# A change to a kernel

A Trainium2 kernel in raw Bass. Each change is traced through the code before it is run; then its result is given, and at the end why.

## The inputs

From the reference program:

~~~python
D_MODEL = 1024
BATCH = 1
SEQ = 256
DEPTH = 1
MIX_WIDTH = D_MODEL
ATT_HEADS = 8
ATT_HEAD_DIM = 64
ATT_W = ATT_HEADS * ATT_HEAD_DIM
ROPE_DIM = ATT_HEAD_DIM // 4
ROPE_THETA = 500000.0
MOBA_BLOCK = 256
MOBA_TOPK = 3
Q_BLOCK = 64
MLSTM_HEADS = 4
MLSTM_QK_DIM = 64
MLSTM_V_DIM = 128
ML_QK_W = MLSTM_HEADS * MLSTM_QK_DIM
ML_V_W = MLSTM_HEADS * MLSTM_V_DIM
MLSTM_CHUNK = 64
D_FF = 4 * D_MODEL
EPS = 1e-6
IN_SPLITS = (ATT_W, ATT_W, ATT_W, ML_QK_W, ML_QK_W, ML_V_W, ML_V_W, MLSTM_HEADS, MLSTM_HEADS)
IN_WIDTH = 3 * ATT_W + 2 * ML_QK_W + 2 * ML_V_W + 2 * MLSTM_HEADS
DEPTH_2 = 2
ATTN_HEADS = 4
HEAD_DIM = 64
ATTN_W = ATTN_HEADS * 2 * HEAD_DIM
ROT_DIM = HEAD_DIM // 4
Q_BLOCK_2 = 128
CONV_W = 512
CONV_K = 31
D_FF_2 = ((int(math.ceil(8 * D_MODEL / 3)) + 255) // 256) * 256
N_BRANCH = 2
Q_OFF = 0
K_OFF = Q_OFF + ATTN_W
V_OFF = K_OFF + ATTN_W
C_OFF = V_OFF + ATTN_W
G_OFF = C_OFF + 2 * CONV_W
N_IN = G_OFF + N_BRANCH * D_MODEL
N_MOD = 6
def setup_inputs(seed=0):
    out = dict(first_inputs(seed))
    for name, value in second_inputs(seed + 1).items():
        if name != "x":
            out[name + "_2"] = value
    return out
def setup_inputs(seed=0):
    import zlib
    import numpy as np
    out = dict(_drawn_inputs(seed))
    spreads = {}
    factors = {'b_igate': 28.357,
     'g_mlstm_out': 3.505,
     'g_mix_post': 3.405,
     'g_mlp_pre': 4.018,
     'g_mlp_post': 4.231,
     'ada_b_2': 3.423,
     'norm1_g_2': 8.0,
     'lambda_q1_2': 6.925,
     'lambda_k1_2': 5.012,
     'subln_g_2': 38.71,
     'dw_conv_b_2': 25.402,
     'conv_ln_g_2': 45.947,
     'conv_ln_b_2': 43.769,
     'norm2_g_2': 8.0,
     'final_g_2': 32.152,
     'lambda_q2_2': 2.698}
    for name, (base, spread) in spreads.items():
        noise = np.random.default_rng([zlib.crc32(name.encode()), seed]).standard_normal(out[name].shape)
        drawn = base * np.exp(spread * noise) if base else spread * noise
        out[name] = __import__('jax').numpy.asarray(drawn.astype(out[name].dtype))
    for name, factor in factors.items():
        out[name] = (out[name] * factor).astype(out[name].dtype)
    return out
~~~

## The kernel

This version passes the check below. Parts that the changes do not touch are left out, as marked.

~~~python
from contextlib import ExitStack
import numpy as np
import concourse.bass as bass
from concourse import mybir
F32 = mybir.dt.float32
F32R = mybir.dt.float32r
I32 = mybir.dt.int32
ALU = mybir.AluOpType
ACT = mybir.ActivationFunctionType
AX = mybir.AxisListType
P = 128
S = 256
TT = S // P
D = 1024
KD = D // P
GF = 512
GT = GF // P
CK = 4
RING = 3
LEAD = 2
EPS = 1e-6
EPS_SUB = 1e-5
QK = 64
# ... lines 24 to 29 stand in the diff
TAPS = 31
WARM = 4
MH = 4
F0 = 32
LAYERS = 2
MODS = 48
ADA_W = D
ADA_T = ADA_W // P
ADA_GROUPS = MODS // ADA_T
ADA_RING = 3
ADA_P = KD
LAMBDA_INIT = [0.8 - 0.6 * float(np.exp(-0.3 * l)) for l in range(LAYERS)]
MAGIC = 1.5 * 2.0 ** 23
TWO_PI = (6.28125, 0.0019350051879882812, 3.0199157663446332e-07)
# ... lines 44 to 50 stand in the diff
    i = np.arange(P)
    c[:, C_ID:C_ID + P] = np.eye(P)
    half = QK // 8
    freq = 500000.0 ** (-np.arange(0, 2 * half, 2, dtype=np.float32) / np.float32(2 * half))
    for p in range(P):
        d = p % QK
        if d < half:
            c[p + half, C_ROT + p] = -1.0
        elif d < 2 * half:
            c[p - half, C_ROT + p] = 1.0
        if d < 2 * half:
            c[p, C_FREQ] = freq[d % half]
    c[:, C_ONE:C_ONE + P] = 1.0
# ... lines 64 to 73 stand in the diff
        self.n = {}
    def __call__(self, name, by=1):
        self.n[name] = self.n.get(name, 0) + by
        return self.n[name]
    def seen(self, name):
        return self.n.get(name, 0)
class Own:
    def __init__(self, eng, sem, steps):
        self.eng, self.sem, self.steps, self.n, self.last = eng, sem, steps, Tally(), None
    def __call__(self, ins, name=None, value=None):
# ... lines 84 to 87 left out
    def settle(self):
        self.eng.wait_ge(self.sem(self.last[0]), self.last[1])
def plan(t):
    chunks, groups = [], {}
    def group(name, w, cols, tiles, start=0):
        _, ids = groups.setdefault(name, (len(groups), []))
        for k in range(start, tiles, CK):
            nk = min(CK, tiles - k)
# ... lines 96 to 127 left out
def two_blocks(nc, t, consts, out):
    chunks, groups = plan(t)
# ... lines 130 to 147 left out
    for l in range(LAYERS):
        srcs += [(("norm1", l), t["norm1_g_2"][l], KD), (("norm2", l), t["norm2_g_2"][l], KD), (("subln", l), t["subln_g_2"][l], 1),
                 (("convb", l), t["dw_conv_b_2"][l], GT), (("lng", l), t["conv_ln_g_2"][l], GT), (("lnb", l), t["conv_ln_b_2"][l], GT)]
# ... lines 151 to 154 left out
    NMOD = LAYERS * MODS
    landed, count = [], [0] * RING
    for c, (nk, parts) in enumerate(chunks):
        count[c % RING] += 16 * len(parts)
        landed.append(count[c % RING])
    whole = [False] * NCH
    for name, (_, ids) in groups.items():
        for c in ids:
            whole[c] = len(name) == 3 and name[1] in ("attn", "conv")
    splits = list(np.cumsum([not w for w in whole]))
    with ExitStack() as ctx:
        def sb(name, shape, dt=F32, on=ctx):
            return on.enter_context(nc.sbuf_tensor(name, shape, dt))
        def ps(name, shape):
            return ctx.enter_context(nc.psum_tensor(name, shape, F32))
        sems = {}
        def sem(name):
# ... lines 172 to 177 stand in the diff
        raw = sb("raw", [P, RING, CK, GF])
        hi = sb("hi", [P, RING, CK, GF], F32R)
        lo = sb("lo", [P, RING, CK, GF], F32R)
        ada_raw = sb("ada_raw", [P, ADA_RING, ADA_W])
        ada_acc = sb("ada_acc", [P, 2, ADA_W])
        cst = sb("cst", [P, C_ALL])
        x = sb("x", [P, KD, S])
        act_hi = sb("act_hi", [P, KD, S], F32R)
        act_lo = sb("act_lo", [P, KD, S], F32R)
        hf = sb("hf", [P, 4, S])
        sq = sb("sq", [P, KD, S])
        rstd = sb("rstd", [P, 2, S])
# ... lines 190 to 193 left out
        convw = sb("convw", [P, LAYERS * GT, TAPS])
        ca = sb("ca", [P, 2, KD])
        cols = sb("cols", [P, 40])
        small = sb("small", [P, 24])
        nlam = sb("nlam", [P, LAYERS])
        mixA = ExitStack()
        qk1 = sb("qk1", [P, KD, S], on=mixA)
        v1 = sb("v1", [P, TT, GF], on=mixA)
        early = ExitStack()
        xin = sb("xin", [P, TT, D], on=early)
        early.close()
        mqk = sb("mqk", [P, 4, S], on=mixA)
        mv = sb("mv", [P, TT, GF], on=mixA)
        mo = sb("mo", [P, 4, S], on=mixA)
        wg = sb("wg", [P, KD, F0 + MH], on=mixA)
        att = ExitStack()
        att_hi = sb("att_hi", [P, 4, S], F32R, on=att)
        att_lo = sb("att_lo", [P, 4, S], F32R, on=att)
        att.close()
        hng = sb("hng", [P, KD, S], on=mixA)
        gbias = sb("gbias", [F0 + MH, 1], on=mixA)
        gate = sb("gate", [4, 8, S], on=mixA)
        acol = sb("acol", [P, TT, 4], on=mixA)
        start = ExitStack()
        rows = sb("rows", [P, P], on=start)
        adab = sb("adab", [P, P], on=start)
# ... lines 220 to 235 stand in the diff
        v2 = sb("v2", [P, TT, GF], on=mixB)
        gates = sb("gates", [P, 16, S], on=mixB)
        cu = sb("cu", [P, GT, S + TAPS - 1], on=mixB)
        cacc = sb("cacc", [P, GT, S], on=mixB)
        csq = sb("csq", [P, GT, S], on=mixB)
        on = sb("on", [P, GT, S], on=mixB)
# ... lines 242 to 247 left out
        outt = sb("outt", [P, TT, D], on=last)
# ... lines 249 to 252 left out
        ident = cst[:, C_ID:C_ID + P]
        rot = cst[:, C_ROT:C_ROT + P]
        ones = cst[:, C_ONE:C_ONE + P]
# ... lines 256 to 258 left out
        def banks(name):
            g = groups[name][0]
            return mm[:, 2 * (g % 2):2 * (g % 2) + 2, :]
        def tile_of(src, f):
            return src[:, f // 2, (f % 2) * S:(f % 2) * S + S]
# ... lines 264 to 277 stand in the diff
            sp.dma_start(cst[:, 0:C_ADD], consts[:, 0:C_ADD]).then_inc(sem("squares_loaded"), 16)
            for half in range(2):
                f = slice(half * D // 2, (half + 1) * D // 2)
                for tt in range(TT):
                    sp.dma_start(xin[:, tt, f], t["x"][0, tt * P:tt * P + P, f]).then_inc(sem(f"x_loaded{half}"), 16)
# ... lines 283 to 285 left out
            for c, (nk, parts) in enumerate(chunks):
# ... lines 287 to 293 left out
                if c >= RING:
                    if whole[c - RING]:
                        sp.wait_ge(sem("mm_done"), c - RING + 1)
                    else:
                        sp.wait_ge(sem("lo_done"), int(splits[c - RING]))
                if c == 2:
                    sp.dma_start(cst[:, C_ADD:], consts[:, C_ADD:]).then_inc(sem("const_loaded"), 16)
                for at, w, src in parts:
                    sp.dma_start(raw[:, c % RING, 0:nk, at:at + w], src).then_inc(sem(f"raw_loaded{c % RING}"), 16)
            for i in range(4):
                kh, tt = i // TT, i % TT
                sp.wait_ge(sem(f"out_ready{kh}"), tt + 1)
                f = slice(kh * GF, kh * GF + GF)
                sp.dma_start(out[0, tt * P:tt * P + P, f], outt[:, tt, f]).then_inc(sem("stored"), 16)
            sp.wait_ge(sem("stored"), 64)
        @block.tensor
        def _(pe):
            n = Tally()
            def bank(i):
                used = n.seen(f"bank{i}")
                n(f"bank{i}")
                if used:
                    pe.wait_ge(sem(f"bank{i}_free"), used)
                return pa if i == "a" else pv[i]
            def full(ins, i):
                ins.then_inc(sem(f"bank{i}_full"), 1)
                filled(i)
            def wait(name, by=1):
                pe.wait_ge(sem(name), n(name, by))
# ... lines 323 to 327 left out
            def tile_products(b0, slot, kk, k, tiles, acts, ends, which=range(3)):
                pairs = products(slot, acts)
                for f in tiles:
                    o = mm[:, b0 + f // 2, (f % 2) * S:(f % 2) * S + S]
                    fs = slice(f * P, f * P + P)
                    for i, (w, a) in enumerate(pairs):
                        if i in which:
                            ins = pe.matmul(o, w[:, kk, fs], a[:, k, :], start=(k == 0 and i == 0 and f % 2 == 0),
                                            stop=(ends and i == len(pairs) - 1), skip_group_check=True)
                return ins
            def begin(name, j):
                g, ids = groups[name]
                c = ids[j]
                if j == 0 and g >= 2:
                    pe.wait_ge(sem(f"group_free{g % 2}"), g // 2)
                if whole[c]:
                    pe.wait_ge(sem(f"raw_loaded{c % RING}"), landed[c])
                else:
                    pe.wait_ge(sem("lo_done"), int(splits[c]))
            def chunk(name, j, *acts, token_major=False, ready=None, per=1):
                g, ids = groups[name]
# ... lines 349 to 352 left out
                for kk in range(nk):
# ... lines 354 to 360 left out
                    if ready and k % per == 0:
                        wait(ready)
# ... lines 363 to 377 left out
                ins.then_inc(sem("mm_done"), 1)
# ... lines 379 to 408 left out
            def keep_warm():
                if n.seen("bank1"):
                    pe.wait_ge(sem("bank1_free"), n.seen("bank1"))
# ... lines 412 to 419 left out
            def scores(qk, u):
                b = bank(0)
                r = slice(QK * (u % 2), QK * (u % 2) + QK)
                q, k = qk[r, u // 2, :], qk[r, 4 + u // 2, :]
                pe.matmul(b[:, 0:P], q[:, 0:P], k[:, 0:P], start=True, stop=True)
                full(pe.matmul(b[:, P:3 * P], q[:, P:S], k, start=True, stop=True), 0)
            turned = []
            def turn(p):
                wait("probs_ready")
                b = bank(1)
                turned.append(n.seen("bank1"))
                for i in range(3):
                    ins = pe.transpose(b[:, i * P:(i + 1) * P], p[:, i * P:(i + 1) * P], ident)
                full(ins, 1)
            def apply_v(pt, v, f0, width, r0, last):
                pe.wait_ge(sem("bank1_free"), turned.pop(0))
                b = bank(2) if r0 == 0 else pv[2]
                o = b[r0:r0 + width, :]
                pe.matmul(o[:, 0:S], v[:, 0, f0:f0 + width], pt[:, 0:S], start=True, stop=False, skip_group_check=True)
                ins = pe.matmul(o[:, P:S], v[:, 1, f0:f0 + width], pt[:, S:3 * P], start=False, stop=True, skip_group_check=True)
                if last:
                    full(ins, 2)
            def head_squares():
                wait("hsq_ready")
                full(pe.matmul(bank("a")[:, 0:S], ones, sq[:, 0, :], start=True, stop=True), "a")
            pe.wait_ge(sem("squares_loaded"), 16)
            for j in range(4):
                if j % 2 == 0:
                    pe.wait_ge(sem(f"x_loaded{j // 2}"), 16 * TT)
# ... lines 449 to 461 left out
            full(pe.matmul(bank(0)[:], ones[0:1, :], posf[0:1, :], start=True, stop=True), 0)
            keep_warm()
            product(("in", 0), act_hi, act_lo, ready="norm_ready")
            pe.wait_ge(sem("conv_weights_loaded"), 32)
            b = bank(2)
            for i in range(LAYERS * GT):
                ins = pe.transpose(b[:, 32 * i:32 * i + TAPS], cwr[0:TAPS, i // GT, (i % GT) * P:(i % GT + 1) * P], ident[0:TAPS, 0:TAPS])
            full(ins, 2)
            chunk(("in", 1), 0, act_hi, act_lo)
            pe.wait_ge(sem(freed(("in", 0))[0]), freed(("in", 0))[1])
            rope(qk1, "q")
            chunk(("in", 1), 1, act_hi, act_lo)
            pe.wait_ge(sem(freed(("in", 1))[0]), freed(("in", 1))[1])
            rope(qk1, "k")
            chunk(("in", 2), 0, act_hi, act_lo, token_major=True)
            wait("lam_ready")
            full(pe.matmul(bank(2)[:, 0:LAYERS], ones[0:1, :], lams[0:1, 8:8 + LAYERS], start=True, stop=True), 2)
            wait("rope_done", 4)
            scores(qk1, 0)
            pe.wait_ge(sem("gate_weights_loaded"), 64)
            b = bank(2)
# ... lines 483 to 510 stand in the diff
                pe.matmul(b[:, 0:S], k[:, 0:P], q, start=True, stop=True)
                full(pe.matmul(b[:, S:3 * P], k[:, P:S], q[:, P:S], start=True, stop=True), 0)
# ... lines 513 to 536 stand in the diff
                else:
                    sum_squares()
                keep_warm()
            for g in range(8):
                product(("up", g), act_hi, act_lo, ready="norm_ready" if g == 0 else None)
            product(("down", 0), u_hi, u_lo, ready="u_ready", per=4)
# ... lines 543 to 549 left out
            for l in range(LAYERS):
                product((l, "in", 3), act_hi, act_lo, ready="norm_ready")
                for g in (4, 0):
                    product((l, "in", g), act_hi, act_lo)
                chunk((l, "in", 1), 0, act_hi, act_lo)
                pe.wait_ge(sem(freed((l, "in", 0))[0]), freed((l, "in", 0))[1])
                rope(qk2, "q")
                chunk((l, "in", 1), 1, act_hi, act_lo)
                chunk((l, "in", 2), 0, act_hi, act_lo, token_major=True)
                pe.wait_ge(sem(freed((l, "in", 1))[0]), freed((l, "in", 1))[1])
# ... lines 560 to 563 left out
                def heads_out(half, ks):
                    name = (l, "attn", half)
                    g, ids = groups[name]
# ... lines 567 to 572 left out
                    if GT - 1 in ks:
                        ins.then_inc(sem("mm_done"), 1)
# ... lines 575 to 579 left out
                for i in range(UNITS):
# ... lines 581 to 583 left out
                    if i % 2 == 0 and i >= 2:
                        if i == 2:
                            pe.wait_ge(sem(freed((l, "in", 2))[0]), freed((l, "in", 2))[1])
# ... lines 587 to 595 left out
                wait("conv_done", GT)
# ... lines 597 to 619 left out
            def turn_output(kh, to):
                wait("outf_ready", GT)
# ... lines 622 to 644 left out
        def _(act):
            a = Own(act, sem, "act_step")
            n = Tally()
            def wait(name, by=1):
                act.wait_ge(sem(name), n(name, by))
            def full(i):
                wait(f"bank{i}_full")
                return pa if i == "a" else pv[i]
            def split(c):
                if c >= NCH or whole[c]:
                    return
                act.wait_ge(sem(f"raw_loaded{c % RING}"), landed[c])
                if c >= RING:
                    act.wait_ge(sem("mm_done"), c - RING + 1)
                nk = chunks[c][0]
                a(act.activation(hi[:, c % RING, 0:nk, :], raw[:, c % RING, 0:nk, :], ACT.Copy), "hi_done")
# ... lines 661 to 663 left out
            def complete(name):
                act.wait_ge(sem("mm_done"), groups[name][1][-1] + 1)
                return banks(name)
            def evacuate(name, dst, func=ACT.Copy, scale=1.0):
                a(act.activation(dst, complete(name), func, scale=scale), *freed(name))
            loaded = [None]
            def log_tables():
                if loaded[0] != "log":
                    act.preload_act_table_set("natural_log_exp_and_others")
                loaded[0] = "log"
            def exp_tables():
                if loaded[0] != "exp":
                    act.preload_act_table_set("exp_and_others")
                loaded[0] = "exp"
            def other(func):
                loaded[0] = None
                return func
            def rstd_from(width, eps, slot, n=S, i="a"):
                log_tables()
                b = full(i)
                a(act.activation(rstd[:, slot, 0:n], b[:, 0:n], ACT.Ln, scale=1.0 / width, bias=small[:, eps:eps + 1]), f"bank{i}_free")
                a.settle()
                a(act.activation(rstd[:, slot, 0:n], rstd[:, slot, 0:n], ACT.Exp, scale=-0.5), "rstd_ready")
            def squares_of_x(ready="x_ready"):
                log_tables()
                for pair in range(KD // 2):
                    wait(ready)
                    k = slice(2 * pair, 2 * pair + 2)
                    a(act.activation(sq[:, k, :], x[:, k, :], ACT.Square), "sq_ready")
            def squares_late(name):
                log_tables()
                for k in (slice(0, 2), slice(2, 4), slice(4, 6), slice(6, 7), slice(7, 8)):
                    if k.stop < KD:
                        wait("x_ready")
                    else:
                        act.wait_ge(sem(freed(name)[0]), freed(name)[1])
# ... lines 700 to 705 left out
            def high(src, dst, ready, done, scale=1.0):
                wait(ready)
                a(act.activation(dst, src, ACT.Copy, scale=scale), done)
# ... lines 709 to 714 left out
            def take_turned(pt):
                a(act.activation(pt, full(1)[:, 0:3 * P], ACT.Copy), "bank1_free")
# ... lines 717 to 724 left out
            rstd_from(D, 0, 0)
            split(1)
            high_of_norm(lambda k: hng[:, k, :])
            wait("c_loaded")
            a(act.activation(ca[:, 0, :], pcols("c"), ACT.Exp, scale=-1.0), "c_exp_ready")
            wait("lam_dots_ready")
            a(act.activation(lams[0:1, 4:8], lams[0:1, 0:4], ACT.Exp), "lam_exps_ready")
            steps(("in", 0))
            evacuate(("in", 0), qk1[:, 0:4, :])
            split(groups[("in", 1)][1][0] + LEAD)
            wait("angles_ready")
            a(act.activation(tabs[:, :, :], tabs[:, :, :], other(ACT.Sin)), "tables_ready")
            split(groups[("in", 1)][1][1] + LEAD)
            evacuate(("in", 1), qk1[:, 4:8, :])
            log_tables()
            split(groups[("in", 2)][1][0] + LEAD)
            exps(0, sA, pA)
            wait("gates_biased")
            a(act.activation(gate[:, 2, :], gate[:, 1, :], ACT.Abs))
            a.settle()
# ... lines 745 to 758 stand in the diff
                    elif name[1] == 3:
                        evacuate(name, mqk[:, :, :])
                    elif name[1] == 4:
                        evacuate(name, mv[:, :, :])
# ... lines 763 to 789 stand in the diff
                for b in range(2):
                    a(act.activation(sq[:, 2 * b:2 * b + 2, :], src[:, b, :].rearrange("p (a s) -> p a s", a=2), ACT.Square), "sq_ready")
                wait("half_done")
                src = banks((stage, 1))
                for b in range(2):
                    if b:
                        complete((stage, 1))
                    a(act.activation(sq[:, 4 + 2 * b:6 + 2 * b, :], src[:, b, :].rearrange("p (a s) -> p a s", a=2), ACT.Square), "sq_ready")
                rstd_from(D, 0, 0)
            for c in groups[("out", 0)][1][1:] + groups[("out", 1)][1][1:]:
                split(c + LEAD)
            post_norm("out")
            squares_of_x()
            rstd_from(D, 0, 1)
            high_of_norm(lambda k: hf[:, k % 4, :])
            for g in range(8):
                steps(("up", g))
                if g:
                    act.wait_ge(sem("u_ready"), g)
                a(act.activation(sq[:, 0:4, :], complete(("up", g)), ACT.Relu), *freed(("up", g)))
                a.settle()
# ... lines 811 to 816 left out
            for l in range(LAYERS):
# ... lines 818 to 833 left out
                def head_of(h):
                    b = pv[2]
                    act.wait_ge(sem("bank2_full"), heads_at[l * ATTN_HEADS + h])
# ... lines 837 to 898 left out
        def _(pool):
# ... lines 900 to 908 left out
            for r, col, bias in ((0, 3072, "b_igate"), (F0, 3072 + MH, "b_fgate")):
                pool.dma_start(wg[:, :, r:r + MH], t["w_in"][0, :, col:col + MH].rearrange("(k p) f -> p k f", p=P)).then_inc(sem("gate_weights_loaded"), 16)
                pool.dma_start(gbias[r:r + MH, :], t[bias].rearrange("o h -> h o")).then_inc(sem("gate_weights_loaded"), 16)
        @block.vector
        def _(dve):
            v = Own(dve, sem, "dve_step")
            n = Tally()
            def wait(name, by=1):
                dve.wait_ge(sem(name), n(name, by))
            def full(i):
                wait(f"bank{i}_full")
                return pv[i]
            def link(ins, name=None, value=None):
                v(ins, name, value)
                v.settle()
            def split(c):
                if c >= NCH or whole[c]:
                    return
                dve.wait_ge(sem("hi_done"), int(splits[c]))
                nk = chunks[c][0]
                v(dve.tensor_tensor(lo[:, c % RING, 0:nk, :], raw[:, c % RING, 0:nk, :], hi[:, c % RING, 0:nk, :].bitcast(F32),
                                    ALU.subtract), "lo_done")
# ... lines 931 to 935 left out
                link(dve.tensor_tensor(modT[:, mc], full(2)[:, 0:ADA_T], adabT[:, mc], ALU.add), "bank2_free")
# ... lines 937 to 955 left out
            def complete(name):
                dve.wait_ge(sem("mm_done"), groups[name][1][-1] + 1)
                return banks(name)
            def low(src, d_hi, d_lo, hi_done, done, scale=None, shift=None):
                wait(hi_done)
                h = d_hi.bitcast(F32)
                if scale is not None:
                    ins = dve.scalar_tensor_tensor(out=d_lo, in0=src, scalar=scale, in1=h, op0=ALU.mult, op1=ALU.subtract)
                elif shift is not None:
                    ins = dve.scalar_tensor_tensor(out=d_lo, in0=src, scalar=shift, in1=h, op0=ALU.add, op1=ALU.subtract)
                else:
                    ins = dve.tensor_tensor(d_lo, src, h, ALU.subtract)
                v(ins, done)
            def normalise(gain, slot, dst, shift=None):
                wait("rstd_ready")
# ... lines 971 to 983 left out
            def conv_work(l):
                for j, k in [(j, 2 * part + a) for part in range(2) for j in range(TAPS) for a in range(2)]:
# ... lines 986 to 990 left out
                    else:
                        dve.wait_ge(sem(f"conv_step{k}"), v.n.seen(f"conv_step{k}"))
                        v(dve.scalar_tensor_tensor(out=cacc[:, k, :], in0=src, scalar=w, in1=cacc[:, k, :], op0=ALU.mult, op1=ALU.add), name)
                    yield
            def softmax_max(u, s):
# ... lines 996 to 1002 left out
                dve.sem_inc(sem("max_ready"), 1)
# ... lines 1004 to 1026 left out
            for j in range(4):
# ... lines 1028 to 1031 left out
                dve.sem_inc(sem("x_tiles_ready"), 1)
# ... lines 1033 to 1039 left out
            link(dve.tensor_copy(adabT[:], b[:, P:P + NMOD]), "bank0_free")
            dve.sem_inc(sem("c_loaded"), 1)
# ... lines 1042 to 1048 left out
            wait("lam_loaded", 16 * 4 * LAYERS)
# ... lines 1050 to 1055 left out
            v(dve.tensor_scalar(convw[:], full(2)[:, 0:32 * LAYERS * GT].rearrange("p (i j) -> p i j", j=32)[:, :, 0:TAPS], 0.5, None, ALU.mult), "bank2_free")
            wait("lam_exps_ready")
            e = lams[0:1, 4:8].rearrange("o (l c) -> o l c", c=2)
            link(dve.tensor_tensor(lams[0:1, 8:10], e[:, :, 1], e[:, :, 0], ALU.subtract))
            link(dve.tensor_scalar(lams[0:1, 8:9], lams[0:1, 8:9], -LAMBDA_INIT[0], None, ALU.add))
            v(dve.tensor_scalar(lams[0:1, 9:10], lams[0:1, 9:10], -LAMBDA_INIT[1], None, ALU.add), "lam_ready")
            b = full(0)
            dve.wait_ge(sem("const_loaded"), 16)
            link(dve.tensor_scalar(hf[:, 2:4, :], b[:].rearrange("p (a s) -> p a s", a=2), cst[:, C_FREQ:C_FREQ + 1], None, ALU.mult), "bank0_free")
            reduce_angles(0, hf[:, 2, :])
            reduce_angles(1, hf[:, 3, :])
            advance(groups[("in", 1)][1][0])
            wait("tables_ready")
            rope(qk1, 0, "q")
            advance(groups[("in", 1)][1][1])
            rope(qk1, 0, "k")
            advance(groups[("in", 2)][1][0])
            link(dve.tensor_copy(nlam[:], full(2)[:, 0:LAYERS]), "bank2_free")
            def gate_rows():
                wait("softplus_ready")
                link(dve.scalar_tensor_tensor(out=gate[:, 3, :], in0=gate[:, 1, :], scalar=0.0, in1=gate[:, 2, :], op0=ALU.min, op1=ALU.subtract))
                link(dve.tensor_tensor_scan(gate[:, 4, :], gate[:, 3, :], gate[:, 7, :], 0.0, ALU.add, ALU.add))
# ... lines 1078 to 1084 stand in the diff
                r = small[:, 14 + 2 * i:16 + 2 * i]
                link(dve.reciprocal(r, small[:, 6 + 2 * i:8 + 2 * i]))
                v(dve.tensor_scalar(p[:, i, 0:P], p[:, i, 0:P], r[:, 0:1], None, ALU.mult))
                v(dve.tensor_scalar(p[:, i, P:3 * P], p[:, i, P:3 * P], r[:, 1:2], None, ALU.mult), "probs_ready")
            def low_of_heads(h):
                low(hf[:, h % 2, :], att_hi[:, h, :], att_lo[:, h, :], "act_hi_ready", "act_ready")
                v.settle()
            softmax_max(0, sA)
            b = full(2)
            wait("gate_weights_loaded", 64)
            v(dve.tensor_scalar(gate[:, 0, :], b[0:MH, 0:S], gbias[0:MH, :], None, ALU.add))
            v(dve.tensor_scalar(gate[:, 1, :], b[F0:F0 + MH, 0:S], gbias[F0:F0 + MH, :], None, ALU.add), "bank2_free")
# ... lines 1097 to 1105 stand in the diff
                    name, j = todoA[i]
# ... lines 1107 to 1163 stand in the diff
                n("sq_ready", rest)
            def post_norm(stage, gain):
                add_squares(2)
                wait("rstd_ready")
                n("half_done")
                n("sq_ready", 4)
                for pair in range(KD // 2):
                    name = (stage, pair // 2)
                    src = complete(name)
                    for a in range(2):
                        k = 2 * pair + a
                        f = k % GT
                        ins = dve.scalar_tensor_tensor(out=hf[:, f, :], in0=tile_of(src, f), scalar=gain[:, k:k + 1], in1=rstd[:, 0, :],
                                                       op0=ALU.mult, op1=ALU.mult)
                        v(ins, *(freed(name) if f == GT - 1 else ()))
                    v.settle()
                    k, f = slice(2 * pair, 2 * pair + 2), slice(2 * (pair % 2), 2 * (pair % 2) + 2)
                    link(dve.tensor_tensor(x[:, k, :], x[:, k, :], hf[:, f, :], ALU.add), "x_ready")
            for c in groups[("out", 0)][1][1:] + groups[("out", 1)][1][1:]:
# ... lines 1183 to 1186 left out
                steps(("up", g))
# ... lines 1188 to 1193 left out
            def update(name, half, gain):
                src = banks(name)
                for f in range(GT):
# ... lines 1197 to 1207 left out
                    if f % 2 and not (half and f == 3):
                        v.settle()
                        dve.sem_inc(sem("x_ready"), 1)
            for l in range(LAYERS):
# ... lines 1212 to 1274 left out
                link(dve.tensor_scalar(hf[:, 2, :], full(0)[:, 0:S], 1.0 / GF, None, ALU.mult), "bank0_free")
                link(dve.tensor_tensor(cacc[:], cacc[:], hf[:, 2:3, :].to_broadcast([P, GT, S]), ALU.subtract), "centred")
                heads_normed(3)
                wait("rstd_ready")
# ... lines 1279 to 1299 left out
                for g in range(11):
# ... lines 1301 to 1304 left out
                    dve.sem_inc(sem("u_f32_ready"), 1)
# ... lines 1306 to 1309 left out
                for half in range(2):
                    ids = groups[(l, "down", half)][1]
# ... lines 1312 to 1320 left out
            wait("rstd_ready")
# ... lines 1322 to 1346 left out
~~~

## The check

Each version is built for the chip and then run in the instruction-level simulator with its race detector on. The run must end, and the outputs must be finite and agree with the reference within bounds. A version can fail by a data race, a semaphore race, a deadlock, NaN or inf, wrong values, a read of memory that it has not written, or a refusal by the build. The simulator fills memory that was never written with NaN and refuses most reads of bytes that still belong to an earlier tile.

## Change 1, to the kernel above

~~~diff
--- before.py
+++ after.py
@@ -24,6 +24,7 @@
 SCALE = QK ** -0.5
 ATTN_HEADS = 4
 FAR = 3e38
+FAR_EXP = 41.0
 TAPS_AT_IN = (5, 8, 8, 8, 8, 0, 8, 0)
 TAPS_IN_UNIT = (8, 8, 8, 8, 8, 8, 14, 14)
 UNITS = 8
@@ -44,7 +45,7 @@
 PI = float(np.float32(np.pi))
 BEFORE_PI = 3.1415925
 C_ID, C_ROT, C_ONE = 0, P, 2 * P
-C_ADD, C_MUL, C_FREQ = 3 * P, 6 * P, 9 * P
+C_ADD, C_UP, C_FREQ = 3 * P, 6 * P, 9 * P
 C_ALL = 9 * P + 1
 def constants():
     c = np.zeros((P, C_ALL), np.float32)
@@ -64,10 +65,9 @@
     tri = np.where(i[None, :] <= i[:, None], 0.0, -1e30)
     c[:, C_ADD:C_ADD + P] = tri
     c[:, C_ADD + 2 * P:C_ADD + 3 * P] = tri
-    up = (i[:, None] <= i[None, :]).astype(np.float32)
-    c[:, C_MUL:C_MUL + P] = up
-    c[:, C_MUL + P:C_MUL + 2 * P] = 1.0
-    c[:, C_MUL + 2 * P:C_MUL + 3 * P] = up
+    up = np.where(i[:, None] <= i[None, :], 0.0, -1e30)
+    c[:, C_UP:C_UP + P] = up
+    c[:, C_UP + 2 * P:C_UP + 3 * P] = up
     return c
 class Tally:
     def __init__(self):
@@ -172,6 +172,7 @@
             if name not in sems:
                 sems[name] = nc.alloc_semaphore(name)
             return sems[name]
+        gate_rows_dram = nc.dram_tensor("gate_rows_dram", [MH, 2 * S], F32).ap()
         mm = ps("mm", [P, 4, GF])
         pa = ps("pa", [P, GF])
         pv = [ps(f"pv{i}", [P, GF]) for i in range(3)]
@@ -220,16 +221,18 @@
         cwr = sb("cwr", [P, LAYERS, GF], on=start)
         posi = sb("posi", [1, 2 * S], I32, on=start)
         posf = sb("posf", [1, 2 * S], on=start)
+        lamr = sb("lamr", [1, LAYERS * 2, 2, QK], on=start)
+        lamp = sb("lamp", [1, LAYERS * 2, QK], on=start)
         start.close()
         sA = sb("sA", [P, 2, 3 * P], on=mixA)
         pA = sb("pA", [P, 2, 3 * P], on=mixA)
         ptA = sb("ptA", [P, 2, 3 * P], on=mixA)
-        bcA = sb("bcA", [P, 2, 2 * S], on=mixA)
+        bcA = sb("bcA", [P, MH, 2 * S], on=mixA)
+        sM = sb("sM", [P, 2, 3 * P], on=mixA)
+        pM = sb("pM", [P, 2, 3 * P], on=mixA)
         emA = sb("emA", [P, 2, S], on=mixA)
-        hmA = sb("hmA", [P, 2, S], on=mixA)
-        lamr = sb("lamr", [1, LAYERS * 2, 2, QK], on=mixA)
-        lamp = sb("lamp", [1, LAYERS * 2, QK], on=mixA)
         lams = sb("lams", [1, 16], on=mixA)
+        hmA = qk1[:, 0:2, :]
         mixA.close()
         mixB = ExitStack()
         qk2 = sb("qk2", [P, KD, S], on=mixB)
@@ -264,14 +267,13 @@
         def freed(name):
             g = groups[name][0]
             return f"group_free{g % 2}", g // 2 + 1
-        fill_at = {0: 0, MH: 1}
         ahead_of_norm = [("out", 1), ("down", 1)] + [(l, stage, 1) for l in range(LAYERS) for stage in ("out", "down")]
         todoA = [(("in", 2), 1)] + [(("in", g), j) for g in (3, 4, 5) for j in range(2)]
         def todoB(l):
             return [((l, "in", g), j) for g in (5, 6, 7, 8) for j in range(2)]
         def out_chunks(l):
             return sorted(groups[(l, "out", 0)][1] + groups[(l, "out", 1)][1])
-        filled, heads_at = Tally(), []
+        filled, heads_at, sums_at, squares_at = Tally(), [], [], []
         block = ctx.enter_context(nc.Block())
         @block.sync
         def _(sp):
@@ -483,28 +485,7 @@
             for k in range(KD):
                 ins = pe.matmul(b[0:F0 + MH, 0:S], wg[:, k, :], hng[:, k, :], start=(k == 0), stop=(k == KD - 1))
             full(ins, 2)
-            for i in range(UNITS + 1):
-                if i < len(todoA):
-                    name, j = todoA[i]
-                    chunk(name, j, act_hi, act_lo, token_major=name in (("in", 2), ("in", 4)))
-                if i + 1 < UNITS:
-                    scores(qk1, i + 1)
-                if i < UNITS:
-                    turn(pA[:, i % 2, :])
-                u = i - 1
-                if u == 0:
-                    pe.wait_ge(sem(freed(("in", 2))[0]), freed(("in", 2))[1])
-                if u >= 0:
-                    apply_v(ptA[:, u % 2, :], v1, u * QK, QK, QK * (u % 2), u % 2 == 1)
-            wait("gate_rows_ready")
-            b = bank(0)
-            for tt in range(TT):
-                ins = pe.transpose(b[:, 4 * tt:4 * tt + 4], gate[:, 5, tt * P:tt * P + P], ident[0:4, 0:4])
-            full(ins, 0)
-            for g in (3, 4):
-                pe.wait_ge(sem(freed(("in", g))[0]), freed(("in", g))[1])
             def m_scores(h):
-                full(pe.matmul(bank(1)[:], ident[0:4, h:h + 1].to_broadcast([4, P]), gate[:, 2:4, :], start=True, stop=True), 1)
                 b = bank(0)
                 r = slice(QK * (h % 2), QK * (h % 2) + QK)
                 q, k = mqk[r, h // 2, :], mqk[r, 2 + h // 2, :]
@@ -513,24 +494,61 @@
             def m_sums(h):
                 wait("mweights_ready")
                 b = bank(2)
-                w = pA[:, h % 2, :]
+                w = pM[:, h % 2, :]
                 f = slice(h * P, (h + 1) * P)
                 pe.matmul(b[:, 0:S], mv[:, 0, f], w[:, 0:S], start=True, stop=False, skip_group_check=True)
                 pe.matmul(b[:, P:S], mv[:, 1, f], w[:, S:3 * P], start=False, stop=True, skip_group_check=True)
                 pe.matmul(b[:, S:2 * S], ones, w[:, 0:S], start=False, stop=False, skip_group_check=True)
                 full(pe.matmul(b[:, S + P:2 * S], ones, w[:, S:3 * P], start=False, stop=True, skip_group_check=True), 2)
-            m_scores(0)
-            for h in range(MH + 1):
+                sums_at.append(filled.seen(2))
+            def out_pieces(half, ks):
+                name = ("out", half)
+                g, ids = groups[name]
+                for k in ks:
+                    j, kk = divmod(k, CK)
+                    if kk == 0:
+                        begin(name, j)
+                    if half == 0:
+                        wait("act_ready")
+                    ins = tile_products(2 * (g % 2), ids[j] % RING, kk, k, range(GT), ((att_hi, att_lo), (act_hi, act_lo))[j], k == KD - 1)
+                    if kk == CK - 1:
+                        ins.then_inc(sem("mm_done"), 1)
+            for i in range(UNITS):
+                if i < len(todoA):
+                    name, j = todoA[i]
+                    chunk(name, j, act_hi, act_lo, token_major=name in (("in", 2), ("in", 4)))
+                if i + 1 < UNITS:
+                    scores(qk1, i + 1)
+                else:
+                    out_pieces(0, (0, 1))
+                    for g in (3, 4):
+                        pe.wait_ge(sem(freed(("in", g))[0]), freed(("in", g))[1])
+                    m_scores(0)
+                turn(pA[:, i % 2, :])
+                u = i - 1
+                if u == 0:
+                    pe.wait_ge(sem(freed(("in", 2))[0]), freed(("in", 2))[1])
+                if u >= 0:
+                    apply_v(ptA[:, u % 2, :], v1, u * QK, QK, QK * (u % 2), u % 2 == 1)
+                if i == 3:
+                    wait("gate_rows_ready")
+                    b = bank(0)
+                    for tt in range(TT):
+                        ins = pe.transpose(b[:, 4 * tt:4 * tt + 4], gate[:, 5, tt * P:tt * P + P], ident[0:4, 0:4])
+                    full(ins, 0)
+            out_pieces(1, (0,))
+            u = UNITS - 1
+            apply_v(ptA[:, u % 2, :], v1, u * QK, QK, QK * (u % 2), True)
+            out_pieces(0, (2,))
+            for h, (half, ks) in enumerate(((1, (1,)), (0, (3,)), (1, (2,)), (1, (3,)))):
+                m_sums(h)
                 if h + 1 < MH:
                     m_scores(h + 1)
-                if h < MH:
-                    m_sums(h)
-                if h in fill_at:
-                    chunk(("out", fill_at[h]), 0, att_hi, att_lo, ready=None if fill_at[h] else "act_ready")
-                if h:
-                    head_squares()
-            for half in range(2):
-                chunk(("out", half), 1, act_hi, act_lo, ready=None if half else "act_ready")
+                out_pieces(half, ks)
+                head_squares()
+                squares_at.append(filled.seen("a"))
+            out_pieces(0, (4, 5, 6, 7))
+            chunk(("out", 1), 1, act_hi, act_lo)
             for late in (True, False):
                 if late:
                     sum_squares_late(((6, 7),))
@@ -745,14 +763,48 @@
             a(act.activation(gate[:, 2, :], gate[:, 2, :], ACT.Exp, scale=-1.0))
             a.settle()
             a(act.activation(gate[:, 2, :], gate[:, 2, :], ACT.Ln, bias=1.0), "softplus_ready")
-            for i in range(UNITS + 1):
+            exp_tables()
+            def m_exps(h):
+                wait("mexp_arg_ready")
+                a(act.activation(sM[:, h % 2, :], sM[:, h % 2, :], ACT.Exp))
+                if h >= 2:
+                    act.wait_ge(sem("head_sum_ready"), h - 1)
+                a(act.activation(emA[:, h % 2, :], bcA[:, h, S:2 * S], ACT.Exp, scale=2.0), "mexp_done")
+            def m_sums_out(h):
+                b = pv[2]
+                act.wait_ge(sem("bank2_full"), sums_at[h])
+                a(act.activation(sq[:, 0, :], b[:, 0:S], ACT.Square), "hsq_ready")
+                a(act.activation(bcA[:, h, 0:S], b[:, S:2 * S], ACT.Square), "den_ready")
+                if h >= 2:
+                    act.wait_ge(sem("of_ready"), MH + h - 1)
+                a(act.activation(hmA[:, h % 2, :], b[:, 0:S], ACT.Copy), "bank2_free", sums_at[h])
+            def m_root(h):
+                log_tables()
+                wait("head_sum_ready")
+                i = h % 2
+                a(act.activation(rstd[:, i, :], emA[:, i, :], ACT.Ln, scale=1.0 / P))
+                a.settle()
+                a(act.activation(rstd[:, i, :], rstd[:, i, :], ACT.Exp, scale=-0.5), "rstd_ready")
+            def m_high(h):
+                high(hf[:, h % 2, :], act_hi[:, 4 + h, :], "of_ready", "act_hi_ready")
+            for i in range(UNITS):
                 if i < len(todoA):
                     name, j = todoA[i]
                     split(groups[name][1][j] + LEAD)
+                else:
+                    m_exps(0)
+                    m_exps(1)
+                    evacuate(("in", 5), mo[:, :, :], ACT.Tanh, 0.5)
                 if i + 1 < UNITS:
                     exps(i + 1, sA, pA)
-                if i < UNITS:
-                    take_turned(ptA[:, i % 2, :])
+                take_turned(ptA[:, i % 2, :])
+                if i == 1:
+                    wait("gate_rows_ready")
+                    act.dma_start(gate_rows_dram[:, :], gate[:, 2:4, :].rearrange("h r s -> h (r s)")).then_inc(sem("gates_out"), 16)
+                if i == 2:
+                    act.wait_ge(sem("gates_out"), 16)
+                    for h in range(MH):
+                        act.dma_start(bcA[:, h, :], gate_rows_dram[h].partition_broadcast(P)).then_inc(sem("gates_spread"), 16)
                 if i < len(todoA) and j == 1:
                     if name[1] == 2:
                         evacuate(name, v1[:, :, :])
@@ -763,27 +815,20 @@
                 if i >= 2 and i % 2 == 0:
                     h = i // 2 - 1
                     high(hf[:, h % 2, :], att_hi[:, h, :], "of_ready", "act_hi_ready")
-            def m_exps(h):
-                a(act.activation(bcA[:, h % 2, :], full(1)[:], ACT.Copy), "bank1_free")
-                wait("mexp_arg_ready")
-                a(act.activation(sA[:, h % 2, :], sA[:, h % 2, :], ACT.Exp), "mexp_done")
-                if h >= 2:
-                    act.wait_ge(sem("hm_ready"), h - 1)
-                a(act.activation(emA[:, h % 2, :], bcA[:, h % 2, S:2 * S], ACT.Exp), "mexp_done")
-            def m_norm(h):
-                wait("hm_ready")
-                a(act.activation(sq[:, 0, :], hmA[:, h % 2, :], ACT.Square), "hsq_ready")
-                rstd_from(P, 0, h % 2)
-                high(hf[:, h % 2, :], act_hi[:, 4 + h, :], "of_ready", "act_hi_ready")
-            m_exps(0)
-            evacuate(("in", 5), mo[:, :, :], other(ACT.Tanh), 0.5)
-            for h in range(MH + 1):
-                if h in fill_at:
-                    split(groups[("out", fill_at[h])][1][0] + LEAD)
-                if h + 1 < MH:
-                    m_exps(h + 1)
+            split(groups[("out", 0)][1][0] + LEAD)
+            high(hf[:, 1, :], att_hi[:, MH - 1, :], "of_ready", "act_hi_ready")
+            for h in range(MH):
+                m_sums_out(h)
+                if h + 2 < MH:
+                    m_exps(h + 2)
                 if h:
-                    m_norm(h - 1)
+                    m_high(h - 1)
+                m_root(h)
+                if h == 2:
+                    split(groups[("out", 1)][1][0] + LEAD)
+            m_high(MH - 1)
+            a.n("banka_free", MH)
+            n("banka_full", MH)
             def post_norm(stage):
                 log_tables()
                 src = complete((stage, 0))
@@ -1078,7 +1123,8 @@
                 link(dve.tensor_tensor(gate[:, 5, :], gate[:, 0, :], gate[:, 4, :], ALU.subtract))
                 link(dve.tensor_tensor_scan(gate[:, 6, :], gate[:, 5, :], gate[:, 5, :], 0.0, ALU.max, ALU.max))
                 link(dve.tensor_scalar(gate[:, 2, :], gate[:, 6, :], -1.0, None, ALU.mult))
-                link(dve.tensor_tensor(gate[:, 3, :], gate[:, 2, :], gate[:, 4, :], ALU.subtract), "gate_rows_ready")
+                link(dve.tensor_tensor(gate[:, 3, :], gate[:, 2, :], gate[:, 4, :], ALU.subtract))
+                link(dve.tensor_scalar(gate[:, 3, :], gate[:, 3, :], FAR_EXP, None, ALU.min), "gate_rows_ready")
             def probs(u, p):
                 i = u % 2
                 wait("exp_done", 2)
@@ -1097,9 +1143,46 @@
             v.settle()
             dve.sem_inc(sem("gates_biased"), 1)
             link(dve.memset(gate[:, 7, :], 0.0))
-            for i in range(UNITS + 1):
-                if i < UNITS:
-                    probs(i, pA)
+            def m_args(h):
+                i = h % 2
+                b = bcA[:, h, :]
+                dve.wait_ge(sem("gates_spread"), 16 * MH)
+                v(dve.scalar_tensor_tensor(out=sM[:, i, 0:S], in0=b[:, 0:S], scalar=acol[:, 0, h:h + 1], in1=cst[:, C_UP:C_UP + S],
+                                           op0=ALU.add, op1=ALU.add))
+                v(dve.scalar_tensor_tensor(out=sM[:, i, S:3 * P], in0=b[:, P:S], scalar=acol[:, 1, h:h + 1], in1=cst[:, C_UP + S:C_UP + 3 * P],
+                                           op0=ALU.add, op1=ALU.add), "mexp_arg_ready")
+            def m_weights(h):
+                i = h % 2
+                wait("mexp_done")
+                link(dve.scalar_tensor_tensor(out=pM[:, i, :], in0=full(0)[:, 0:3 * P], scalar=SCALE, in1=sM[:, i, :],
+                                              op0=ALU.mult, op1=ALU.mult), "bank0_free")
+                dve.sem_inc(sem("mweights_ready"), 1)
+            def m_larger(h):
+                i = h % 2
+                wait("den_ready")
+                link(dve.tensor_tensor(emA[:, i, :], emA[:, i, :], bcA[:, h, 0:S], ALU.max))
+            def m_total(h):
+                i = h % 2
+                dve.wait_ge(sem("banka_full"), squares_at[h])
+                link(dve.scalar_tensor_tensor(out=emA[:, i, :], in0=emA[:, i, :], scalar=EPS * P, in1=pa[:, 0:S], op0=ALU.mult, op1=ALU.add), "banka_free", squares_at[h])
+                dve.sem_inc(sem("head_sum_ready"), 1)
+            def m_final(h):
+                i = h % 2
+                wait("rstd_ready")
+                link(dve.scalar_tensor_tensor(out=hf[:, 2 + i, :], in0=hmA[:, i, :], scalar=cols[:, 32 + h:33 + h], in1=rstd[:, i, :],
+                                              op0=ALU.mult, op1=ALU.mult))
+                if h == 0:
+                    dve.wait_ge(sem(freed(("in", 5))[0]), freed(("in", 5))[1])
+                v(dve.scalar_tensor_tensor(out=hf[:, i, :], in0=mo[:, h, :], scalar=1.0, in1=hf[:, 2 + i, :], op0=ALU.add, op1=ALU.mult), "of_ready", MH + h + 1)
+            def m_low(h):
+                low(hf[:, h % 2, :], act_hi[:, 4 + h, :], act_lo[:, 4 + h, :], "act_hi_ready", "act_ready")
+                v.settle()
+            def take_heads(h):
+                v(dve.tensor_copy(hf[:, h % 2, :], full(2)[:, 0:S]), "bank2_free")
+                v.settle()
+                dve.sem_inc(sem("of_ready"), 1)
+            for i in range(UNITS):
+                probs(i, pA)
                 if i == 0:
                     gate_rows()
                 if i < len(todoA):
@@ -1107,57 +1190,36 @@
                     advance(groups[name][1][j])
                 if i + 1 < UNITS:
                     softmax_max(i + 1, sA)
+                if i == 3:
+                    link(dve.tensor_copy(acol[:].rearrange("p t h -> p (t h)"), full(0)[:, 0:8]), "bank0_free")
                 if i % 2 == 1 and i >= 3:
                     low_of_heads(i // 2 - 1)
+                if i == 5:
+                    m_args(0)
+                if i == 6:
+                    m_args(1)
                 if i >= 2 and i % 2 == 0:
-                    h = i // 2 - 1
-                    v(dve.tensor_copy(hf[:, h % 2, :], full(2)[:, 0:S]), "bank2_free")
-                    v.settle()
-                    dve.sem_inc(sem("of_ready"), 1)
-            low_of_heads(UNITS // 2 - 1)
-            link(dve.tensor_copy(acol[:].rearrange("p t h -> p (t h)"), full(0)[:, 0:8]), "bank0_free")
-            def m_args(h):
-                dve.wait_ge(sem("bank1_free"), UNITS + h + 1)
-                i = h % 2
-                v(dve.tensor_scalar(sA[:, i, 0:S], bcA[:, i, 0:S], acol[:, 0, h:h + 1], 0.0, ALU.add, ALU.min))
-                v(dve.tensor_scalar(sA[:, i, S:3 * P], bcA[:, i, P:S], acol[:, 1, h:h + 1], 0.0, ALU.add, ALU.min), "mexp_arg_ready")
-            def m_weights(h):
-                i = h % 2
-                wait("mexp_done", 2)
-                link(dve.tensor_tensor(sA[:, i, :], sA[:, i, :], cst[:, C_MUL:C_MUL + 3 * P], ALU.mult))
-                link(dve.scalar_tensor_tensor(out=pA[:, i, :], in0=full(0)[:, 0:3 * P], scalar=SCALE, in1=sA[:, i, :],
-                                              op0=ALU.mult, op1=ALU.mult), "bank0_free")
-                dve.sem_inc(sem("mweights_ready"), 1)
-            def m_out(h):
-                i = h % 2
-                b = full(2)
-                d = hf[:, 2 + i, :]
-                link(dve.tensor_tensor(d, b[:, S:2 * S], emA[:, i, :], ALU.max))
-                link(dve.scalar_tensor_tensor(out=d, in0=b[:, S:2 * S], scalar=-1.0, in1=d, op0=ALU.mult, op1=ALU.max))
-                link(dve.reciprocal(d, d))
-                link(dve.tensor_tensor(hmA[:, i, :], b[:, 0:S], d, ALU.mult), "bank2_free")
-                dve.sem_inc(sem("hm_ready"), 1)
-            def m_final(h):
-                i = h % 2
-                wait("rstd_ready")
-                link(dve.scalar_tensor_tensor(out=hf[:, 2 + i, :], in0=hmA[:, i, :], scalar=cols[:, 32 + h:33 + h], in1=rstd[:, i, :],
-                                              op0=ALU.mult, op1=ALU.mult))
-                dve.wait_ge(sem(freed(("in", 5))[0]), freed(("in", 5))[1])
-                v(dve.scalar_tensor_tensor(out=hf[:, i, :], in0=mo[:, h, :], scalar=1.0, in1=hf[:, 2 + i, :], op0=ALU.add, op1=ALU.mult), "of_ready", MH + h + 1)
-                low(hf[:, i, :], act_hi[:, 4 + h, :], act_lo[:, 4 + h, :], "act_hi_ready", "act_ready")
-                v.settle()
-            m_args(0)
+                    take_heads(i // 2 - 1)
             m_weights(0)
-            for h in range(MH + 1):
-                if h in fill_at:
-                    split(groups[("out", fill_at[h])][1][0] + LEAD)
+            take_heads(MH - 1)
+            split(groups[("out", 0)][1][0] + LEAD)
+            low_of_heads(MH - 1)
+            for h in range(MH):
+                m_larger(h)
                 if h + 1 < MH:
-                    m_args(h + 1)
                     m_weights(h + 1)
-                if h < MH:
-                    m_out(h)
                 if h:
                     m_final(h - 1)
+                m_total(h)
+                if h:
+                    m_low(h - 1)
+                if h + 2 < MH:
+                    m_args(h + 2)
+            m_final(MH - 1)
+            m_low(MH - 1)
+            split(groups[("out", 1)][1][0] + LEAD)
+            n("bank2_full", MH)
+            v.n("bank2_free", MH)
             def add_squares(rest):
                 wait("sq_ready", 2)
                 v(dve.tensor_tensor(sq[:, 0:2, :], sq[:, 0:2, :], sq[:, 2:4, :], ALU.add), "sq_added")
~~~

### Trace

1. Hunks in order.
- Constants: adds `FAR_EXP`; the multiplicative mask becomes the additive `C_UP`.
- Memory: adds DRAM `gate_rows_dram`; `lamr`/`lamp` move to the `start` stack; `bcA` grows to [P,4,512]; `sM` and `pM` are new; `hmA` becomes a view of `qk1[:, 0:2, :]`.
- Tallies: `fill_at` goes; `sums_at` and `squares_at` arrive.
- PE: bank 1 broadcast removed from `m_scores`; `out_pieces` interleaves the out-product; the gate transpose moves to i=3.
- ACT: new `m_exps`, `m_sums_out`, `m_root`, `m_high`, DMAs on `gates_out`/`gates_spread`, and a new head loop.
- DVE: clamp of `gate[:, 3]`; new `m_args`, `m_weights`, `m_larger`, `m_total`, `m_final`, `m_low`, `take_heads`, and a new head loop.

2. Does the `start` alias hurt? Bytes in `start`: rows 0-512, adab to 1024, cwr to 5120, posi to 7168, posf to 9216, lamr to 11264, lamp to 12288. `sA`, `pA`, `ptA` fill 9216, then `bcA` lies over lamr and lamp. The DMA into `bcA` follows ACT's wait on `gate_rows_ready`, raised by DVE after its lambda work. The printed order keeps them apart.

3. Space: mixA changes by +4096 (bcA) +6144 (sM, pM) -2048 (hmA) -3072 (lamr, lamp), which is +5120 bytes. Lines 190-193 and 242-247 are left out, so no total can be formed.

4. Mask: `np.zeros` leaves the middle block 0. `sM[:, i, 0:S]` takes `C_UP:C_UP+S`, and `sM[:, i, S:3*P]` takes the block from `C_UP+2P`. Masked arguments near -1e30 give 0 after Exp. For s <= t, row 2 is minus the running maximum, so arguments are at most 0 up to rounding. DVE waited for `const_loaded` earlier.

5. Formula: n * (sum(n²)/P + EPS*d²)^-0.5 equals the old normalisation of n/d. `emA` holds d² from `scale=2.0`, and the clamp at 41 gives exp(82), about 4e35, which is finite.

6. DMA chain: `gates_out` reaches 16 before the four broadcasts are issued. DVE waits for `16 * MH` = 64 on `gates_spread`, the full total. The Trainium skill's DMA page warns about intermediate counts on a shared semaphore; the full total leaves no such gap. ACT's first read of `bcA` follows `mexp_arg_ready`, which DVE raises after that wait.

7. Bank 0 order. PE: scores(0) to scores(4), transposes at i=3, scores(5) to scores(7), then m_scores(0). DVE: softmax_max(0) to (4), acol at i=3, softmax_max(5) to (7), m_weights(0). They match. `acol` is written at i=3 and first read by m_args(0) at i=5.

8. Bank 2: DVE frees it in take_heads(3), and PE's m_sums(0) waits for that. ACT then waits `sums_at[0]` before reading and freeing, so the increments of the two engines are chained. `hmA` lies over q tiles 0 and 1, whose PE reads precede m_sums(0).

9. ACT head loop, h=0. Order: `m_sums_out(0)`, `m_exps(2)`, no `m_high`, `m_root(0)`.
- m_exps(2) waits for the third `mexp_arg_ready`. DVE at h=0 runs m_larger(0), m_weights(1), m_total(0), m_args(2).
- m_total(0) needs head_squares of h=0. PE reaches it: m_sums(0), m_scores(1), out_pieces(1,(1,)), head_squares, with `hsq_ready` already raised. So m_args(2) is reached.
- m_exps(2) then waits `head_sum_ready` >= 1, already true, and writes `emA[:, h % 2, :]`, slot 0.

10. Who still needs slot 0? m_root(0) reads `emA[:, i, :]` with i = 0, after m_exps(2) on the same queue. m_total(0) stored head 0's total there, and `EXP` of head 2's row now replaces it. The guard `act.wait_ge(sem("head_sum_ready"), h - 1)` orders the write after DVE's total but does nothing for ACT's own later read.

11. Is that write even complete at the read? The write carries `mexp_done`, for which ACT never waits. Before the read stand `log_tables()` and `wait("head_sum_ready")`, whose value 1 was reached before the write. No `a.settle()` stands between. This code settles other dependent ACT pairs, such as the Ln and Exp on `rstd` inside m_root itself. The VectorE page of the Trainium skill says a same-engine read after write needs a semaphore, and reports a stale ScalarE accumulator output. What the table preload orders is not stated. The read of `emA[:, 0, :]` is therefore unordered with the write, and no printed line closes it.

12. ACT h=1: m_sums_out(1), then m_exps(3), then m_high(0). m_exps(3) waits for the fourth `mexp_arg_ready`, raised by m_args(3). DVE h=1 runs m_larger(1), m_weights(2), m_final(0), m_total(1), `m_low(h - 1)`, then m_args(3).
- m_low(0) waits `act_hi_ready` from m_high(0). Heads 0 to 3 of attention used exactly the four earlier increments.
- m_high(0) stands behind m_exps(3). So ACT waits for DVE's m_args(3), and DVE waits for ACT's m_high(0): a cycle, whatever the timing.

13. Remaining places. `sq[:, 0, :]` rewritten at h=1 follows bank2_full of m_sums(1), behind head_squares(0) on PE. `pM` slot 0 is rewritten after m_scores(2), behind m_sums(0). `out_pieces(0, (0,1,2,3))` takes four `act_ready` counts for four attention heads. These hold.

14. Weighing: two faults stand. The unsettled write and read of `emA` slot 0 comes at h=0, before the deadlock at h=1. The deadlock is certain on every schedule once h=1 is reached, but the h=0 pair executes first on every schedule, and a race detector that tracks same-engine completion would stop there. If it treats ACT's queue or the table preload as ordering, the run would hang instead. The forecast is a data race on `emA`, with the hang as close second.

Verdict before the run: it fails with a data race (chance of passing: 2 in 100).

### Result

The version failed with a data race.

~~~text
RaceCondition: Single-core race (core 0)
READ(emA) without proper synchronization with prior op WRITE(emA) which is Activation instruction #96, but this READ is only synchronized with Activation instructions through #93.
Prior Instruction I-9429 : ACT Activation wait:S[head_sum_ready]>=1 out=[dt.float32@emA_set:[[512, 128], [1, 256]]] in=[dt.float32@bcA_set+1280:[[2048, 128], [1, 256]], 0, 2, 0] func=ActivationFunctionType.Exp  update:S[mexp_done]++1
Current Instruction I-9432 : ACT Activation wait:S[head_sum_ready]>=1 out=[dt.float32@rstd_set:[[512, 128], [1, 256]]] in=[dt.float32@emA_set:[[512, 128], [1, 256]], 0, 0.0078125, 0] func=ActivationFunctionType.Ln  update:S[act_step]++1
~~~

## Trying a fix

Steps 10 and 11 found it: write #96 (wait `head_sum_ready`>=1, update `mexp_done`) is `m_exps(2)`, and I-9432 is the Ln of `m_root(0)`. Settling would keep the wrong row; the root must read first. Step 12's cycle needs `m_high(h - 1)` ahead of `m_exps(h + 2)` too.

~~~diff
--- before.py
+++ after.py
@@ -820,9 +820,9 @@
             for h in range(MH):
                 m_sums_out(h)
-                if h + 2 < MH:
-                    m_exps(h + 2)
                 if h:
                     m_high(h - 1)
                 m_root(h)
+                if h + 2 < MH:
+                    m_exps(h + 2)
                 if h == 2:
                     split(groups[("out", 1)][1][0] + LEAD)
~~~

The settle inside `m_root(h)` covers its read of `emA` before `m_exps(h + 2)` rewrites the slot. `m_low(0)` now gets its count before ACT waits for `m_args(3)`. `m_weights(2)` needs `m_exps(2)`, which follows `m_total(0)` and closes no cycle; head 3 is alike. Counts and space stay as they were. A later fault in the tallies after the heads, or in the values, could still have been hidden, but the printed orders fit, so a pass is likely. Chance of passing: 82 in 100.

The patched version passed the check.

The pass confirms that the new order of the ACT loop ends in the simulator without a race or a hang; it was not run on a chip. The patch cures the fault. It gives up issuing `m_exps(h + 2)` before the root, where ACT waits for `head_sum_ready`. The wait of `m_exps(h + 2)` for `head_sum_ready` is now redundant, since `m_root(h)`, just before it, waits for the same count, `h + 1`. No run tested the move of `m_high(h - 1)` alone.

## Why change 1 failed

The rule is that queue order alone does not order a write and a later read on the same engine. It comes from the message and fits the warning of the Trainium skill's VectorE page. Before the change ACT wrote `emA` but never read it: the reader was DVE's `m_out`, and the wait for `hm_ready` ordered ACT's rewrite of the slot after that read.

A chip would be harmed too: even in perfect order `m_root(0)` would take head 2's exponential as head 0's sum. The failing version was not run there.

The trace in hindsight. The forecast was right. Steps 10 and 11 decided it. The result settles the doubt in steps 11 and 14: neither ACT's queue nor the table preload counted as ordering for the checker. The second fault, of step 12, follows from the printed code, but the failing run stopped before it could show. The patched version lacks it, because `m_high(0)` now precedes `m_exps(3)`. Step 3 formed no total because of left-out lines; step 2 leaned on partly printed lambda work.

To carry over. When work for head h+2 is moved ahead in a two-slot software pipeline, list every remaining reader of slot h % 2, those on the same engine included. A wait for the other engine's last write does not protect this engine's own later read, and each new wait should be traced around the loop for a cycle.
